# A change to a kernel

A Trainium2 kernel in raw Bass. Each change is traced through the code before it is run; then its result is given, and at the end why.

## The inputs

From the reference program:

~~~python
D_MODEL = 1024
BATCH = 1
SEQ = 256
DEPTH = 2
N_MIXERS = 2
N_EVEN = (DEPTH + 1) // 2
N_ODD = DEPTH // 2
NORM_EPS = 1e-6
RWKV_HEAD_DIM = 64
RWKV_HEADS = D_MODEL // RWKV_HEAD_DIM
LORA_DECAY = 64
LORA_AAA = 64
LORA_MV = 32
LORA_GATE = 160
LNX_EPS = 64e-5
N_SHIFT_MIX = 6
S5_GROUP = 16
S5_GROUPS = D_MODEL // S5_GROUP
S5_STATE = 64
S5_DT_MIN = 1e-3
S5_DT_MAX = 1e-1
S5_EIG_MAX = -1e-4
D_FF = 2816
N_EXPERTS = 8
TOP_K = 2
D_EXPERT = 3584
MOE_BLOCK = 256
kernel_name = 'rwkv7_s5_moe_hybrid'
~~~

The reference program's inputs, by name, type and shape:

~~~text
x: float32 [1, 256, 1024]
norm_mix: float32 [2, 1024]
norm_ffn: float32 [2, 1024]
final_norm: float32 [1024]
rwkv_mu: float32 [1, 6, 1024]
rwkv_w_rkv: float32 [1, 3, 1024, 1024]
rwkv_w0: float32 [1, 1024]
rwkv_w1: float32 [1, 1024, 64]
rwkv_w2: float32 [1, 64, 1024]
rwkv_a0: float32 [1, 1024]
rwkv_a1: float32 [1, 1024, 64]
rwkv_a2: float32 [1, 64, 1024]
rwkv_g1: float32 [1, 1024, 160]
rwkv_g2: float32 [1, 160, 1024]
rwkv_k_k: float32 [1, 1024]
rwkv_k_a: float32 [1, 1024]
rwkv_r_k: float32 [1, 16, 64]
rwkv_lnx_w: float32 [1, 1024]
rwkv_lnx_b: float32 [1, 1024]
rwkv_w_o: float32 [1, 1024, 1024]
rwkv_v0: float32 [0, 1024]
rwkv_v1: float32 [0, 1024, 32]
rwkv_v2: float32 [0, 32, 1024]
s5_lam_re: float32 [1, 64, 64]
s5_lam_im: float32 [1, 64, 64]
s5_log_step: float32 [1, 64]
s5_b_re: float32 [1, 64, 64, 16]
s5_b_im: float32 [1, 64, 64, 16]
s5_c_re: float32 [1, 64, 16, 64]
s5_c_im: float32 [1, 64, 16, 64]
s5_d: float32 [1, 1024]
s5_w_glu: float32 [1, 1024, 2048]
s5_b_glu: float32 [1, 2048]
ffn_gate: float32 [1, 1024, 2816]
ffn_up: float32 [1, 1024, 2816]
ffn_down: float32 [1, 2816, 1024]
moe_router: float32 [1, 1024, 8]
moe_gate: float32 [1, 8, 1024, 3584]
moe_up: float32 [1, 8, 1024, 3584]
moe_down: float32 [1, 8, 3584, 1024]
~~~

## The kernel

This version passes the check below. Parts that the changes do not touch are left out, as marked.

~~~python
from contextlib import ExitStack
import math
import numpy as np
import concourse.bass as bass
from concourse import mybir
F32 = mybir.dt.float32
I32 = mybir.dt.int32
U32 = mybir.dt.uint32
ALU = mybir.AluOpType
ACT = mybir.ActivationFunctionType
F32R = mybir.dt.float32r
AX_X = mybir.AxisListType.X
P = 128
D = 1024
T = 256
KC = D // P
HEADS, HD = 16, 64
FF, FE, NEXP = 2816, 3584, 8
STATES = 64
CH = 64
NORM_EPS, LNX_EPS = 1e-6, 64e-5
DECAY = math.exp(-0.5)
MAGIC = 1.5 * 2.0 ** 23
TWO_PI = 6.283185
# ... lines 25 to 31 stand in the diff
NQ = 4
CHUNKS = T // STEP
FM = FE // P
NP = FM // 2
PAIR_SLOT = (0, 1, 2, 3, 0, 1, 2, 0, 1, 2, 0, 1, 2, 3)
WIDE, NARROW = 3 * D, 2 * D
LEVELS = 6
PARAMS = ["mix0", "mix1", "ffn0", "ffn1", "final", "mu0", "mu1", "mu2", "mu3", "mu4", "mu5", "w0", "a0",
          "k_k", "k_a", "r_k", "ln_w", "ln_b", "s5_d", "glu_a", "glu_b"]
C_ID, C_ONE, C_HEAD, C_M2, C_EYE, C_LVL = 0, 128, 256, 384, 512, 576
# ... lines 42 to 48 left out
SUM = slice(32, 32 + HEADS)
# ... lines 50 to 71 left out
def build(nc, xT, prm_d, con_d, wsq, wffn, wglu, wmoe, lora1_d, lora2_d, s5p_d, s5b_d, s5c_d, rout_d, out_d):
    with ExitStack() as ctx:
        base = 16512
        usable = 229368
        def at(name, shape, dt, off_kb=None, off=None):
            o = base + (int(off_kb * 1024) if off is None else off)
            n = int(np.prod(shape[1:])) * 4
            assert o + n <= usable, (name, o, n)
            return nc.alloc_sbuf_tensor_at(name, shape, dt, offset=o)
        names = {}
        def S(name):
            if name not in names:
# ... lines 84 to 89 stand in the diff
        WLO = at("WLO", [P, 2, WIDE], F32R, 48)
        GLUW = at("GLUW", [P, NGLU, NARROW], F32, 8)
        HT = at("HT", [P, KC, T], F32, 72)
        CON = at("CON", [P, C_END], F32, 80)
        PRM = at("PRM", [P, len(PARAMS) * KC], F32, off=80 * 1024 + C_END * 4)
        NT_OFF = 80 * 1024 + C_END * 4 + len(PARAMS) * KC * 4
        NT = at("NT", [P, T], F32, off=NT_OFF)
        ROUT = at("ROUT", [P, KC, 8], F32, off=NT_OFF + T * 4)
        RG = (NT_OFF + T * 4 + KC * 8 * 4 + 1023) // 1024
# ... lines 99 to 101 left out
        VV = at("VV", [P, KC, T], F32, r(16))
        SG = at("SG", [P, KC, T], F32, r(24))
        AG = at("AG", [P, KC, T], F32, r(32))
        KK = at("KK", [P, KC, T], F32, r(40))
        CS = at("CS", [P, KC, T], F32, r(48))
        WD = at("WD", [P, KC, T], F32, r(56))
        XW = at("XW", [P, KC, T], F32, r(48))
        XA = at("XA", [P, KC, T], F32, r(56))
        XK = at("XK", [P, KC, T], F32, r(64))
# ... lines 111 to 116 stand in the diff
        LORA2 = at("LORA2", [P, 3, D], F32, 57)
        TL = at("TL", [P, T], F32, 69)
        NV = at("NV", [P, T], F32, 69)
        TG = at("TG", [P, 2, T], F32, 70)
        KSQ = at("KSQ", [P, KC, T], F32, r(88))
        KAM = at("KAM", [P, KC, T], F32, r(96))
        T3 = at("T3", [P, KC, T], F32, r(80))
        AR = at("AR", [P, KC, 2, 2, 2, CH], F32, r(64))
        WC = at("WC", [P, KC, 4], F32, off=r(116) * 1024)
# ... lines 126 to 131 left out
        PA = [at(f"PA{n}", [P, 2, 8, 2, CH], F32, o) for n, o in enumerate((48, r(104)))]
# ... lines 133 to 135 left out
        LT = [at(f"LT{n}", [P, NG, 8, CH], F32, r(o)) for n, o in enumerate((56, 16))]
# ... lines 137 to 145 left out
        BD = [at(f"BD{n}", [P, 2, 32, 16], F32, o) for n, o in enumerate((r(0), r(4), r(8)))]
        CD = [at(f"CD{n}", [P, 2, 32, 16], F32, r(o)) for n, o in enumerate((96, 100, 104, 108))]
        BCT = [at(f"BCT{n}", [P, 32, 16], F32, r(o)) for n, o in enumerate((12, 14))]
# ... lines 149 to 152 left out
        BBT = [at(f"BBT{n}", [P, 2, KC, P], F32, r(o)) for n, o in enumerate((80, 104, 96, 56))]
        TAP = [at(f"TAP{n}", [P, 4, STEP, 32], F32, off=80 * 1024 + o * 4) for n, o in enumerate((C_RST, C_M2))]
# ... lines 155 to 176 left out
        EXA = [at(f"EXA{n}", [P, 2, NARROW], F32, o) for n, o in enumerate((r(0), r(16), r(32), 0))]
        EXB = [at(f"EXB{n}", [P, 2, D], F32, o) for n, o in enumerate((r(48), r(100), 16, r(64)))]
        LOA = [at(f"LOA{n}", [P, 2, NARROW], F32R, o) for n, o in enumerate((r(0), r(16), r(32), 0))]
        LOB = [at(f"LOB{n}", [P, 2, D], F32R, o) for n, o in enumerate((r(48), r(100), 16, r(64)))]
        WH = at("WH", [P, 4, WIDE], F32R, 24)
# ... lines 182 to 185 left out
        XTOK = at("XTOK", [P, 2, D], F32, r(72))
# ... lines 187 to 190 left out
        OH = at("OH", [P, D], F32R, r(92))
        OL = at("OL", [P, D], F32R, r(96))
# ... lines 193 to 205 left out
        def prm(name, j=None):
            o = PARAMS.index(name) * KC
            if j is None:
                return PRM[:, o:o + KC].unsqueeze(2).to_broadcast([P, KC, T])
            return PRM[:, o + j:o + j + 1]
        def half(bank, h):
            return PS[:, bank, h * T:(h + 1) * T]
        def flat(ap):
            return ap.rearrange("p a b -> p (a b)")
        def item(n):
            return RING[:, n % NRING, :], S(f"f_in{n % NRING}"), 16 * (n // NRING + 1)
# ... lines 217 to 223 stand in the diff
            return S(f"m{part}_in{slot}"), (b * PAIR_SLOT.count(slot) + turn) * 16
        def slot_before(p):
            return max(x for x in range(p - NP, p) if PAIR_SLOT[x % NP] == PAIR_SLOT[p])
        def after(b, p):
            return (b, p) if p < NP else (b + 1, p - NP)
        ROUNDS = {4: (0, 0), 5: (0, 2), 6: (None, 0), 8: (1, 0), 9: (1, 2), 10: (2, 0), 11: (2, 2), 12: (3, 0), 13: (3, 2)}
        TURNED = (0, 6, 10, 14)
        Y_BANK = (4, 0, 1, 2)
        RG_AT = (None, 0, 2, 1)
        G_BANK = (5, 6, 7, 3)
        W_BANK = (6, 0, 1, 2)
        norm_sum = [half(7, 0)] * 3 + [half(0, 0)] * 2
        halves = (slice(0, KC // 2), slice(KC // 2, KC))
# ... lines 237 to 245 left out
        def _(sp):
            for n, h in enumerate(halves):
# ... lines 248 to 250 left out
            def load(n, src):
                dest, landed, _ = item(n)
                sp.dma_start(dest[:, 0:src.shape[1]], src).then_inc(landed, 16)
            for n in range(NRING):
# ... lines 255 to 259 left out
            for n in range(NRING, NSQ):
                sp.wait_ge(S("used"), n - NRING + 1)
                load(n, wsq[ORDER[n]])
            for t in range(NFFN):
                if t < 2:
                    sp.wait_ge(S("used"), 15)
                else:
                    sp.wait_ge(S("f_alo"), 2 * (t - 1))
                sp.dma_start(FRA[:, t % 2, :], wffn[t][:, 0:NARROW]).then_inc(S(f"fa_in{t % 2}"), 16)
                if t >= 2:
                    sp.wait_ge(S("f_blo"), t - 1)
                sp.dma_start(FRB[:, t % 2, :], wffn[t][:, NARROW:WIDE]).then_inc(S(f"fb_in{t % 2}"), 16)
            sp.wait_ge(S("used"), NSQ + NFFN)
            for t in range(NGLU):
                sp.dma_start(GLUW[:, t, :], wglu[t]).then_inc(glu_in(t)[0], 16)
            def load_a(b, p, ex):
                two = wmoe[bass.ds(ex * FM + 2 * p, 2)].rearrange("e p c -> p e c")
                sp.dma_start(EXA[PAIR_SLOT[p]][:, :, :], two[:, :, 0:NARROW]).then_inc(expert_in("a", b, 2 * p)[0], 16)
            def load_b(b, p, ex):
                two = wmoe[bass.ds(ex * FM + 2 * p, 2)].rearrange("e p c -> p e c")
                sp.dma_start(EXB[PAIR_SLOT[p]][:, :, :], two[:, :, NARROW:WIDE]).then_inc(expert_in("b", b, 2 * p)[0], 16)
            def load_block(b, ex, first=False):
                for p in range(NP + 1):
                    if p < NP:
                        if not first or slot_before(p) >= 0:
# ... lines 285 to 288 left out
                    if p > 0:
                        if not first or slot_before(p - 1) >= 0:
# ... lines 291 to 302 left out
            for n, h in enumerate(halves):
# ... lines 304 to 307 left out
        def _(act):
# ... lines 309 to 313 left out
            for n, h in enumerate(halves):
                act.wait_ge(S(f"x_in{n}"), 16)
                square(0, XX, h)
            root(0)
            def project_out(m, part, dest):
                act.wait_ge(S("used"), 4 * m + part + 1)
                act.activation(flat(dest[:, 2 * part:2 * part + 2, :]), PS[:, part % 2, :], ACT.Copy)\
                   .then_inc(S("sq_out"), 1)
            def sigmoids(dest, name, bank):
# ... lines 323 to 330 stand in the diff
            act.activation(TL[64:128, :], PS[64:128, 2, 0:T], ACT.Copy).then_inc(S("lora_act"), 1)
# ... lines 332 to 340 stand in the diff
            sigmoids(AG, "a0", 4)
            def decays(g):
                pair = slice(2 * g, 2 * g + 2)
                act.wait_ge(S("cs"), 2 * g + 2)
                act.activation(flat(WD[:, pair, :]), flat(CS[:, pair, :]), ACT.Exp, scale=-DECAY).then_inc(S("expd"), 1)
                act.activation(flat(SG[:, pair, :]), flat(SG[:, pair, :]), ACT.Exp, scale=-DECAY).then_inc(S("expd"), 1)
# ... lines 347 to 360 stand in the diff
            for g in range(NG):
                pair = slice(2 * g, 2 * g + 2)
                for n, dest in enumerate((VT, KT, BT)):
                    act.wait_ge(S("t_ps"), 4 * g + n + 1)
                    act.activation(dest[:, pair, :, :].rearrange("p a b c -> p (a b c)"), PS[:, 4 + n, :], ACT.Copy)\
                       .then_inc(S("t_sb"), 1)
                act.wait_ge(S("t_ps"), 4 * g + 4)
                act.activation(PA[g // 2][:, g % 2, :, 1, :], PS[:, 7, :].rearrange("p (a b) -> p a b", b=CH), ACT.Copy)\
                   .then_inc(S("t_sb"), 1)
            for g in range(NG):
                act.wait_ge(S("pv_ps"), g + 1)
                act.activation(PA[g // 2][:, g % 2, :, 0, :], PS[:, g % 2, :].rearrange("p (a b) -> p a b", b=CH), ACT.Copy)\
                   .then_inc(S("pv_sb"), 1)
            for m in range(4 * (LEVELS - 1)):
                act.wait_ge(S("y_ps"), m + 1)
                act.activation(flat(YS[:, m % 4]), PS[:, m % 2, :], ACT.Copy).then_inc(S("y_sb"), 1)
            for g in range(NG):
                act.wait_ge(S("ug_ps"), g + 1)
                act.activation(PA[g // 2][:, g % 2, 0:4, :, :].rearrange("p a b c -> p (a b c)"), PS[:, 0, :], ACT.Copy)\
                   .then_inc(S("ug_act"), 1)
            for c in range(3):
                act.wait_ge(S("c_ps"), c + 1)
                act.activation(flat(SS[:, c]), PS[:, 5 + c, :], ACT.Copy).then_inc(S("s_sb"), 1)
            for g in range(2):
                act.wait_ge(S("yt_ps"), g + 1)
                act.activation(flat(YY[:, 2 * g:2 * g + 2, :]), PS[:, Y_BANK[g], :], ACT.Copy).then_inc(S("yt_act"), 1)
            for g in range(NG):
                pair = slice(2 * g, 2 * g + 2)
# ... lines 389 to 392 left out
            def ffn_hi_a(t, h):
                if h == 0:
                    act.wait_ge(S(f"fa_in{t % 2}"), 16 * (t // 2 + 1))
                cols = slice(h * D, (h + 1) * D)
                act.activation(WHI[:, t % 2, cols], FRA[:, t % 2, cols], ACT.Copy).then_inc(S("f_ahi"), 1)
            def ffn_hi_b(t):
                act.wait_ge(S(f"fb_in{t % 2}"), 16 * (t // 2 + 1))
                act.activation(WHI[:, t % 2, NARROW:WIDE], FRB[:, t % 2, :], ACT.Copy).then_inc(S("f_bhi"), 1)
            for t in range(4):
                act.wait_ge(S("h_out"), t + 1)
                square(1, SQB, slice(2 * t, 2 * t + 2))
            act.wait_ge(S("used"), 16)
# ... lines 405 to 408 left out
            for n in range(4):
                pair = slice(2 * n, 2 * n + 2)
                act.wait_ge(S("n_out"), 8 + 2 * (n + 1))
                act.activation(flat(FH[:, pair, :]), flat(HNF[:, pair, :]), ACT.Copy).then_inc(S("f_hi"), 1)
# ... lines 413 to 421 left out
            def expand(dest, src, m, scale=1.0):
                for h in range(2):
                    own = slice(h * STATES, (h + 1) * STATES)
                    act.activation(dest[own, m, :, 16 * h:16 * h + 16], src[own, m, :, :], ACT.Copy, scale=scale)\
                       .then_inc(S("blk"), 1)
            def turned_back(k, n):
# ... lines 428 to 430 left out
                act.activation(flat(BBT[k][:, n // 2, n % 2 * 4:n % 2 * 4 + 4, :]), PS[:, 3, :], ACT.Copy).then_inc(S("bt_sb"), 1)
            def tap_back(n):
                act.wait_ge(S("bb"), 10)
                act.wait_ge(S("bt_ps"), 4 + n + 1)
                act.activation(TAP[n][:, :, :, :].rearrange("p a b c -> p (a b c)"), PS[:, 3, :], ACT.Copy).then_inc(S("bt_sb"), 1)
            def round_back(t, x):
                if t in ROUNDS:
                    k, n = ROUNDS[t]
                    if k is None:
# ... lines 440 to 442 left out
            def between(t):
# ... lines 444 to 452 left out
                if t in (2, 7, 8, 10):
                    dest, src, ready = {2: (0, 1, 2), 7: (1, 2, 12), 8: (2, 1, 14), 10: (1, 2, 16)}[t]
                    act.wait_ge(S("bb"), ready)
# ... lines 456 to 459 left out
                    for m in range(2):
                        expand(BK[dest], BD[src], m)
# ... lines 462 to 466 left out
                if t in (16, 20):
                    n = (16, 20).index(t)
                    part = slice(NQ * n, NQ * n + NQ)
                    act.wait_ge(S("table"), NQ * (n + 1))
                    for x in (SIN, COS):
                        act.activation(flat(x[:, part, :]), flat(x[:, part, :]), ACT.Sin, scale=TWO_PI).then_inc(S("trig"), 1)
            for t in range(NFFN):
                act.wait_ge(S("f_ps"), t + 1)
                act.activation(FSG[:, t % 2, :], half(t % 3, 0), ACT.Silu).then_inc(S("f_silu"), 1)
                round_back(t, 0)
                if t + 2 < NFFN:
                    ffn_hi_a(t + 2, 0)
                act.wait_ge(S("f_mul"), t + 1)
                act.activation(FHH[:, t % 2, :], FHF[:, t % 2, :], ACT.Copy).then_inc(S("f_hh"), 1)
                if t + 2 < NFFN:
                    ffn_hi_a(t + 2, 1)
                if t + 1 < NFFN:
                    if t >= 1:
                        act.wait_ge(S("used"), NSQ + t)
# ... lines 486 to 488 left out
            for n, h in enumerate(halves):
# ... lines 490 to 495 left out
            def hi_a(b, n):
                act.wait_ge(*expert_in("a", b, n))
                act.activation(WH[:, n % 4, 0:NARROW], EXA[PAIR_SLOT[n // 2]][:, n % 2, :], ACT.Copy).then_inc(S("m_ahi"), 1)
            def hi_b(b, n):
                act.wait_ge(*expert_in("b", b, n))
                act.activation(WH[:, n % 4, NARROW:WIDE], EXB[PAIR_SLOT[n // 2]][:, n % 2, :], ACT.Copy).then_inc(S("m_bhi"), 1)
            for t in range(NGLU):
                act.wait_ge(S("glu_used"), t + 1)
                act.activation(GSG[:, t % 4, :], half(4 + t % 4, 1), ACT.Sigmoid, bias=prm("glu_b", t)).then_inc(S("g_sig"), 1)
                if t < NGLU - 1:
                    act.wait_ge(S("h_out"), 6 + t + 1)
                    square(3, SQG, slice(t, t + 1))
# ... lines 508 to 516 left out
            for b in range(2):
                act.wait_ge(S("xt_ps"), b + 1)
                act.activation(XTOK[:, b, :], flat(PS[:, 1 + 3 * b:3 + 3 * b, :]), ACT.Copy, scale=RT[:, b, 13, 0:1])\
# ... lines 520 to 522 left out
            def gathered(b):
                act.wait_ge(S("xg_ps"), b + 2)
                act.activation(flat(XGH[:, :, :]), flat(PS[:, 5:7, :]), ACT.Copy).then_inc(S("xg_hi"), 1)
# ... lines 526 to 529 left out
            def turned(b, p):
                act.wait_ge(S("ht_ps"), b * NP + p + 1)
                act.activation(flat(MHH[:, :, :]), PS[:, 4, 0:2 * P], ACT.Copy).then_inc(S("m_hh"), 1)
            def step(b, p, first, last):
                fresh = first and p == 0
# ... lines 535 to 539 left out
                if p == 0 and not first:
                    act.wait_ge(S("m_used"), b * NP)
                    act.activation(OH[:, :], flat(PS[:, 2:4, :]), ACT.Copy, scale=GSL[:, 0:1]).then_inc(S("o_hi"), 1)
# ... lines 543 to 550 left out
                if p == 3:
                    act.wait_ge(S("selt_ps"), b + 1)
                    act.activation(SELT[:, :], PS[:, 7, 0:T], ACT.Copy).then_inc(S("selt"), 1)
            def steps(b, first, last):
                for p in range(NP):
                    step(b, p, first, last)
            act.wait_ge(S("xg_ps"), 1)
            act.activation(flat(XGH[:, halves[0], :]), PS[:, 5, :], ACT.Copy).then_inc(S("xg_hi"), 1)
            act.wait_ge(S("xg_ps"), 2)
            act.activation(flat(XGH[:, halves[1], :]), PS[:, 6, :], ACT.Copy).then_inc(S("xg_hi"), 1)
# ... lines 561 to 570 left out
            act.activation(OH[:, :], flat(PS[:, 2:4, :]), ACT.Copy, scale=GSL[:, 0:1]).then_inc(S("o_hi"), 1)
            for n, h in enumerate(halves):
# ... lines 573 to 576 left out
        def _(pe):
            def norm_part(n, sq, part, start, stop, per=1):
                pe.wait_ge(S("sq"), (0, 2, 6, 8, 15)[n] + part + 1)
                for k in range(part * per, part * per + per):
# ... lines 581 to 590 left out
            def products(outs, w, x, ready=None, first=0):
                for h, out in enumerate(outs):
                    for k in range(KC):
                        if ready and h == 0:
                            pe.wait_ge(S(ready), first + k + 1)
                        mm = pe.matmul(out, w[:, h * D + k * P:h * D + (k + 1) * P], x[:, k, :], start=k == 0, stop=k == KC - 1)
                return mm
            def project(m, part, x):
                t = 4 * m + part
                w, landed, value = item(t)
                pe.wait_ge(landed, value)
# ... lines 602 to 609 stand in the diff
                return mm
            def lora_out(rows, bank):
                for j in range(KC):
                    mm = pe.matmul(half(bank + j // 2, j % 2), LORA2[rows, 0, j * P:(j + 1) * P], TL[rows, :],
                                   start=True, stop=True)
                mm.then_inc(S("lora2_mm"), 1)
            for part in range(4):
                project(0, part, XK)
            pe.wait_ge(S("lora_in"), 32)
            pe.wait_ge(S("mixed"), 16)
            lora_in(XW, (0, 64), PS[0:64, 2, 0:T]).then_inc(S("lora_mm"), 1)
            pe.wait_ge(S("mixed"), 24)
            lora_in(XA, (64, 128), PS[64:128, 2, 0:T]).then_inc(S("lora_mm"), 1)
            pe.wait_ge(S("mixed"), 32)
            lora_in(XG, (128, 256), half(3, 0))
# ... lines 625 to 634 stand in the diff
                mm.then_inc(S(done), 1)
            def sums_of_heads(src, bank, done):
                for j in range(KC):
                    mm = pe.matmul(PS[SUM, bank, 0:T], CON[:, C_HSEL + 16 * j:C_HSEL + 16 * j + 16], src[:, j, :],
                                   start=j == 0, stop=j == KC - 1)
                mm.then_inc(S(done), 1)
            def spread(bank, done):
                for j in range(KC):
                    mm = pe.matmul(half(bank + j // 2, j % 2), LORA2[SUM, 2, j * P:(j + 1) * P], NV[SUM, :],
                                   start=True, stop=True)
                mm.then_inc(S(done), 1)
# ... lines 646 to 658 stand in the diff
            project(2, 2, XV)
            project(2, 3, XV)
            rows = (slice(0, CH), slice(CH, P))
            units = [(jj, c2, hh) for jj in range(2) for c2 in range(2) for hh in range(2)]
            def unit_of(jj, c, hh):
                return 4 * jj + c // 2 * 2 + hh
            def local_products(g):
                for n, src in enumerate((AG, KQ)):
                    if g > 0:
                        pe.wait_ge(S("m_sb"), 4 * (g - 1) + 2 * n + 2)
                    for jj in range(2):
                        for c2 in range(2):
                            for odd in range(2):
                                for hh in range(2):
                                    j, c = 2 * g + jj, 2 * c2 + odd
                                    cols = (2 * jj + c2) * P
                                    mm = pe.matmul(PS[rows[odd], 2 * n + hh, cols:cols + P], src[rows[hh], j, c * CH:(c + 1) * CH],
                                                   AR[rows[hh], j, c2, :, 1 - odd, :], start=True, stop=True)
                    mm.then_inc(S("m_ps"), 1)
            def by_token(g):
                for n, src in enumerate((VV, WD, SG)):
                    if g > 0:
                        pe.wait_ge(S("t_sb"), 4 * (g - 1) + n + 1)
                    for jj in range(2):
                        for c2 in range(2):
                            cols = (2 * jj + c2) * P
                            tr = pe.transpose(PS[:, 4 + n, cols:cols + P], src[:, 2 * g + jj, c2 * P:(c2 + 1) * P], ident)
# ... lines 686 to 688 left out
                for jj in range(2):
                    for c2 in range(2):
                        cols = (2 * jj + c2) * P
                        tr = pe.transpose(PS[:, 7, cols:cols + P], flat(AR[:, 2 * g + jj, c2, 0, :, :]), ident)
# ... lines 693 to 758 left out
            def into_states(g):
# ... lines 760 to 764 left out
                for c in range(3):
                    tok, c2 = rows[c % 2], c // 2
                    for jj in range(2):
                        for hh in range(2):
                            j, n, hc = 2 * g + jj, unit_of(jj, c, hh), slice(hh * HD, (hh + 1) * HD)
# ... lines 770 to 779 left out
                for jj in range(2):
                    for c in (1, 2, 3):
                        for hh in range(2):
# ... lines 783 to 786 left out
                            cols = P + (jj if c == 2 else 2 * jj + c // 2) * CH
                            mm = pe.matmul(PS[rows[hh], bank, cols:cols + CH], ug[tok, g % 2, n, 1, :], MB[tok, 1, g, n, :],
# ... lines 789 to 799 left out
            def own_outputs(g, odd):
# ... lines 801 to 811 left out
                for jj in range(2):
                    for c2 in range(2):
                        for hh in range(2):
                            j, c = 2 * g + jj, 2 * c2 + odd
                            n, tok, hc = unit_of(jj, c, hh), rows[odd], slice(hh * HD, (hh + 1) * HD)
# ... lines 817 to 822 left out
            def gates(g):
# ... lines 824 to 827 left out
                for j in (2 * g, 2 * g + 1):
                    out = half(bank, j % 2)
# ... lines 830 to 845 left out
            pe.wait_ge(S("sq_out"), 12)
# ... lines 847 to 884 left out
            def sums_of_pair(g):
                pe.wait_ge(*((S("yt_act"), g + 1) if g < 2 else (S("yt_dve"), g - 1)))
                for j in (2 * g, 2 * g + 1):
                    mm = pe.matmul(half(Y_BANK[g], j % 2), head_ones, YY[:, j, :], start=True, stop=True)
# ... lines 889 to 896 left out
            def spread_pair(g):
                for j in (2 * g, 2 * g + 1):
                    mm = pe.matmul(half(Y_BANK[g], j % 2), LORA2[SUM, 2, j * P:(j + 1) * P], NV[SUM, :], start=True, stop=True)
# ... lines 900 to 910 left out
            for t in range(12, 16):
                w, landed, value = item(t)
                pe.wait_ge(landed, value)
                for h in range(2):
                    for k in range(KC):
# ... lines 916 to 919 left out
                        mm = pe.matmul(half(W_BANK[t - 12], h), w[:, h * D + k * P:h * D + (k + 1) * P], T1[:, k, :],
                                       start=k == 0, stop=k == KC - 1)
                mm.then_inc(S("used"), 1)
# ... lines 923 to 925 left out
            def three(out, w, first, xh, xl, k_count, start, stop, pairs=False):
                mm = None
                for k in range(k_count):
                    if pairs and k % 2 == 0:
                        pe.wait_ge(S("f_lo"), k // 2 + 1)
                    cols = slice(first + k * P, first + (k + 1) * P)
                    wh, wl = WHI[:, w, cols], WLO[:, w, cols]
                    for n, (a, b) in enumerate(((wh, xh(k)), (wh, xl(k)), (wl, xh(k)))):
# ... lines 934 to 936 left out
            def ffn_gate_up(t):
# ... lines 938 to 940 left out
                for h in range(2):
                    if t == 0 and h == 1:
                        pe.wait_ge(S("f_alo"), 2)
                    mm = three(half(t % 3, h), t % 2, h * D, lambda k: FH[:, k, :], lambda k: FL[:, k, :], KC, True, True,
                               t == 0 and h == 0)
                mm.then_inc(S("f_ps"), 1)
            def ffn_down(t):
                pe.wait_ge(S("f_blo"), t + 1)
                pe.wait_ge(S("f_hl"), t + 1)
                for n in range(KC):
                    mm = three(half(4 + n // 2, n % 2), t % 2, NARROW + n * P, lambda k: FHH[:, t % 2, :],
                               lambda k: FHL[:, t % 2, :], 1, t == 0 and n % 2 == 0, True)
                mm.then_inc(S("used"), 1)
            def turn_round(k, n):
# ... lines 955 to 958 left out
                for c in range(4):
                    first = 4 * (n % 2 * 4 + c)
                    tr = pe.transpose(PS[:, 3, c * P:(c + 1) * P], flat(BK[(0, 1, 2, 1)[k]][:, n // 2, first:first + 4, :]), ident)
# ... lines 962 to 972 left out
            def prepare(t, x):
                if t in ROUNDS:
                    k, n = ROUNDS[t]
                    if k is None:
# ... lines 977 to 979 left out
            for t in range(NFFN):
# ... lines 981 to 985 left out
            ffn_down(NFFN - 1)
# ... lines 987 to 989 left out
            strip = lambda q: slice(32 * q, 32 * q + 32)
            def drive(part):
                for cc in range(4):
                    c = 4 * part + cc
                    if part == 0 or cc == 0:
                        pe.wait_ge(S("n_out"), 16 + (c + 1 if part == 0 else KC))
                    for m in range(2):
                        for i in range(STEP):
                            for q in range(NQ):
                                first = m * T + cc * CHUNKS
                                mm = pe.matmul(PS[:, 4 * part + q, first:first + CHUNKS], BBT[STEP - 1 - i][strip(q), m, c, :],
# ... lines 1001 to 1004 left out
            def taps(part):
                for c in range(4 * part, 4 * part + 4):
# ... lines 1007 to 1013 left out
            def read_out(part):
                pe.wait_ge(S("s_prod"), 16 * (part + 1))
                for cc in range(4):
                    c = 4 * part + cc
# ... lines 1018 to 1025 left out
            def glu_part(t, chunks, first):
                for h in range(2):
                    for k in chunks:
                        if t == 0 and h == 0:
                            pe.wait_ge(S("s_y"), k // 2 + 1)
                        mm = pe.matmul(half(4 + t % 4, h), GLUW[:, t, h * D + k * P:h * D + (k + 1) * P], HN[:, k, :],
                                       start=first and h == 0 and k == chunks[0], stop=k == KC - 1, skip_group_check=True)
# ... lines 1033 to 1091 left out
            def gate_up(b, p, turn_of=None):
                pe.wait_ge(S("m_alo"), b * FM + 2 * p + 2)
                for k in range(KC):
# ... lines 1095 to 1098 left out
                    cols = slice(k * T, (k + 1) * T)
                    hi, lo = WH[:, 2 * (p % 2):2 * (p % 2) + 2, cols], LOA[PAIR_SLOT[p]][:, :, cols]
                    for m, (x, w) in enumerate(((XGH, hi), (XGH, lo), (XGL, hi))):
# ... lines 1102 to 1108 left out
            def down(b, p):
                pe.wait_ge(S("m_blo"), b * FM + 2 * p + 2)
                pe.wait_ge(S("m_hl"), b * NP + p + 1)
                for e in range(2):
                    for c in range(2):
                        cols = slice(c * 512, (c + 1) * 512)
                        hi, lo = WH[:, (2 * p + e) % 4, NARROW + c * 512:NARROW + (c + 1) * 512], LOB[PAIR_SLOT[p % NP]][:, e, cols]
                        for m, (x, w) in enumerate(((MHH, hi), (MHH, lo), (MHL, hi))):
# ... lines 1117 to 1136 left out
            def scatter(blocks, part):
                pe.wait_ge(S("o_lo"), blocks)
                if part == 1:
                    pe.wait_ge(S("h_moe"), 2 * blocks + 1)
                for n in range(4 * part, 4 * part + 4):
                    out = half(5 + n // 2 % 2, n % 2)
# ... lines 1143 to 1145 left out
            def block(b, first, last):
                pe.wait_ge(S("xg_lo"), 1 if first else b + 2)
                for p in range(NP):
                    if p > 0:
                        gate_up(b, p, (b, p - 1))
                        if p == 1 and not first:
                            scatter(b, 0)
                        down(b, p - 1)
                        if p == 1 and not first:
                            scatter(b, 1)
                    elif first:
# ... lines 1157 to 1162 left out
                    if p == NP - 2 and not last:
                        if not first:
# ... lines 1165 to 1183 left out
        def _(dve):
# ... lines 1185 to 1187 left out
            def norm(n, gain, dest, between=None, behind=None):
                dve.wait_ge(S("n_sum"), n + 1)
                ts(NT[:, :], norm_sum[n], 1.0 / D, NORM_EPS, ALU.mult, ALU.add).then_inc(S("n_var"), 1)
# ... lines 1191 to 1194 left out
                for j in range(KC):
                    stt(dest[:, j, :], HT[:, j, :], prm(gain, j), NT[:, :], ALU.mult, ALU.mult).then_inc(S("n_out"), 1)
# ... lines 1197 to 1206 left out
            for n, h in enumerate(halves):
                dve.wait_ge(S("n_out"), 4 * n + 4)
                tt(XX[:, h, :], HNP[:, h, 0:T], HNP[:, h, 1:T + 1], ALU.subtract).then_inc(S("xx"), 1)
            def mix(m, dest):
                for j in range(KC):
                    if m == 1 and j % 4 == 0:
                        dve.wait_ge(S("xx"), j // 4 + 1)
                    stt(dest[:, j, :], XX[:, j, :], prm(f"mu{m}", j), HNP[:, j, 1:T + 1], ALU.mult, ALU.add)\
                        .then_inc(S("mixed"), 1)
            def states(g):
                pair = slice(2 * g, 2 * g + 2)
# ... lines 1218 to 1223 left out
            def gated(g):
                pair = slice(2 * g, 2 * g + 2)
                gate = PS[:, G_BANK[g], :].rearrange("p (u t) -> p u t", u=2)
                dve.wait_ge(S("gate_ps"), (2, 3, 4, 1)[g])
                gain = PRM[:, PARAMS.index("ln_w") * KC + 2 * g:PARAMS.index("ln_w") * KC + 2 * g + 2]
                tt(GG[:, pair, :], gate, gain.unsqueeze(2).to_broadcast([P, 2, T]), ALU.mult).then_inc(S("gated"), 1)
                tt(T3[:, pair, :], T3[:, pair, :], gate, ALU.mult).then_inc(S("gated"), 1)
            mix(1, XK)
            mix(3, XW)
            mix(4, XA)
# ... lines 1234 to 1242 stand in the diff
                pair = slice(2 * g, 2 * g + 2)
                dve.tensor_tensor_scan(flat(CS[:, pair, :]), CON[:, C_RST:C_RST + 512], flat(SG[:, pair, :]), 0.0,
# ... lines 1245 to 1250 stand in the diff
            link(stt(flat(KQ[:, :, :]), flat(KAM[:, :, :]), 1.0, flat(KQ[:, :, :]), ALU.add, ALU.mult))
            dve.wait_ge(S("kk_ps"), 1)
# ... lines 1253 to 1261 stand in the diff
            link(tt(flat(AG[:, :, :]), flat(AG[:, :, :]), flat(KK[:, :, :]), ALU.mult))
            dve.wait_ge(S("rk"), 8)
            by_chunk = "p u (c t) -> p (u c) t"
            for g in range(NG):
                pair = slice(2 * g, 2 * g + 2)
                tokens = lambda x: x[:, pair, :].rearrange(by_chunk, t=CH)
                own = lambda x, odd: x[:, pair, :].rearrange("p u (c e t) -> p u c e t", e=2, t=CH)[:, :, :, odd, :]
                last = WC[:, pair, :].rearrange("p u c -> p (u c)").unsqueeze(2).to_broadcast([P, 8, CH])
                dve.wait_ge(S("expd"), 3 * g + 3)
# ... lines 1271 to 1280 left out
            dve.wait_ge(S("kk_ps"), 3)
            dve.wait_ge(S("sq_out"), 12)
# ... lines 1283 to 1286 left out
            dve.wait_ge(S("used"), 12)
            for g in range(NG):
                for n, dest in enumerate((MB, MK)):
                    dve.wait_ge(S("m_ps"), 2 * g + n + 1)
                    for hh in range(2):
                        tt(dest[:, :, g, hh::2, :].rearrange("p k u t -> p u k t"),
# ... lines 1293 to 1306 left out
            for g in range(NG):
                pair = slice(2 * g, 2 * g + 2)
# ... lines 1309 to 1320 left out
            for g in range(NG):
                pair = slice(2 * g, 2 * g + 2)
# ... lines 1323 to 1327 left out
            def scaled(g):
                pair = slice(2 * g, 2 * g + 2)
# ... lines 1330 to 1340 left out
            for g in range(NG):
                pair = slice(2 * g, 2 * g + 2)
# ... lines 1343 to 1347 left out
            for t in range(4):
                dve.wait_ge(S("used"), 12 + t + 1)
                tt(flat(HT[:, 2 * t:2 * t + 2, :]), flat(HT[:, 2 * t:2 * t + 2, :]), PS[:, W_BANK[t], :], ALU.add).then_inc(S("h_out"), 1)
            dve.wait_ge(S("h_out"), 4)
            def ffn_lo_a(t, h):
                dve.wait_ge(S("f_ahi"), 2 * t + h + 1)
                cols = slice(h * D, (h + 1) * D)
                tt(WLO[:, t % 2, cols], FRA[:, t % 2, cols], WHI[:, t % 2, cols].bitcast(F32), ALU.subtract)\
                    .then_inc(S("f_alo"), 1)
            def ffn_lo_b(t):
                dve.wait_ge(S("f_bhi"), t + 1)
                tt(WLO[:, t % 2, NARROW:WIDE], FRB[:, t % 2, :], WHI[:, t % 2, NARROW:WIDE].bitcast(F32), ALU.subtract)\
                    .then_inc(S("f_blo"), 1)
            def input_low(n):
                pair = slice(2 * n, 2 * n + 2)
                dve.wait_ge(S("f_hi"), n + 1)
                tt(flat(FL[:, pair, :]), flat(HNF[:, pair, :]), flat(FH[:, pair, :]).bitcast(F32), ALU.subtract).then_inc(S("f_lo"), 1)
            norm(1, "ffn0", HNF[:, :, :], lambda: ffn_lo_a(0, 0), input_low)
# ... lines 1366 to 1375 left out
            link(ts(q(9), q(3), MAGIC, MAGIC, ALU.add, ALU.subtract))
            tt(q(8), q(3), q(9), ALU.subtract).then_inc(S("p_dve"), 1)
            def parameters():
# ... lines 1379 to 1387 left out
                link(tt(q(14), q(14), q(11), ALU.subtract))
# ... lines 1389 to 1403 left out
                link(tt(q(15), q(15), q(14), ALU.subtract))
# ... lines 1405 to 1408 left out
            def complex_by(dest, src, c_re, c_im):
                u, w = BCT
                for m, op in ((0, ALU.subtract), (1, ALU.add)):
# ... lines 1412 to 1414 left out
                    tt(u[:, :, :], src[:, m], coef(c_re), ALU.mult)
                    link(tt(w[:, :, :], src[:, 1 - m], coef(c_im), ALU.mult))
                    tt(dest[:, m], u[:, :, :], w[:, :, :], op).then_inc(S("bb"), 1)
            def table(n):
                sin, cos = SIN[:, n, :], COS[:, n, :]
                tiles = [(slice(cc * CHUNKS, (cc + 1) * CHUNKS), 16 * (n // NQ) + 4 * cc + n % NQ) for cc in range(4)]
# ... lines 1421 to 1423 left out
                link(ts(cos, cos, MAGIC, None, ALU.subtract))
                for own, j in tiles:
                    stt(SIN[:, n, own], tok, S5T[:, 8, j:j + 1], COS[:, n, own], ALU.mult, ALU.subtract).then_inc(S("t_sin"), 1)
                dve.wait_ge(S("t_sin"), 4 * n + 4)
                link(ts(cos, sin, 0.25, MAGIC, ALU.add, ALU.add))
                link(ts(cos, cos, MAGIC, 0.25, ALU.subtract, ALU.subtract))
                tt(cos, sin, cos, ALU.subtract).then_inc(S("table"), 1)
                dve.wait_ge(S("table"), n + 1)
            def prepare(t):
# ... lines 1433 to 1460 left out
                elif t == 19:
                    dve.wait_ge(S("bt_ps"), 18)
                    for part in range(2):
                        own = MAG[:, NQ * part:NQ * part + NQ, :].rearrange("p q (c n) -> p q c n", c=4)
                        mag = S5T[:, 20, 16 * part:16 * part + 16].rearrange("p (c q) -> p q c", q=NQ)
# ... lines 1466 to 1469 left out
            for t in range(NFFN):
                dve.wait_ge(S("f_silu"), t + 1)
                tt(FHF[:, t % 2, :], FSG[:, t % 2, :], half(t % 3, 1), ALU.mult).then_inc(S("f_mul"), 1)
                if t + 2 < NFFN:
                    ffn_lo_a(t + 2, 0)
                dve.wait_ge(S("f_hh"), t + 1)
                tt(FHL[:, t % 2, :], FHF[:, t % 2, :], FHH[:, t % 2, :].bitcast(F32), ALU.subtract).then_inc(S("f_hl"), 1)
                if t + 2 < NFFN:
                    ffn_lo_a(t + 2, 1)
                if t + 1 < NFFN:
                    ffn_lo_b(t + 1)
                prepare(t)
            dve.wait_ge(S("used"), NSQ + NFFN)
            for n, h in enumerate(halves):
# ... lines 1484 to 1494 left out
            def rotate(n):
# ... lines 1496 to 1499 left out
                tt(SA[:, v, 1, :], SA[:, v, 1, :], SB_[:, v, 0, :], ALU.subtract).then_inc(S("s_rot"), 1)
# ... lines 1501 to 1517 left out
            def lo_a(b, n):
                dve.wait_ge(S("m_ahi"), b * FM + n + 1)
                slot = PAIR_SLOT[n // 2]
                tt(LOA[slot][:, n % 2, :], EXA[slot][:, n % 2, :], WH[:, n % 4, 0:NARROW].bitcast(F32), ALU.subtract)\
                    .then_inc(S("m_alo"), 1)
            def lo_b(b, n):
                dve.wait_ge(S("m_bhi"), b * FM + n + 1)
                slot = PAIR_SLOT[n // 2]
                tt(LOB[slot][:, n % 2, :], EXB[slot][:, n % 2, :], WH[:, n % 4, NARROW:WIDE].bitcast(F32), ALU.subtract)\
                    .then_inc(S("m_blo"), 1)
            for t in range(NGLU):
                dve.wait_ge(S("g_sig"), t + 1)
                stt(GHF[:, t % 4, :], half(4 + t % 4, 0), prm("glu_a", t), GSG[:, t % 4, :], ALU.add, ALU.mult).then_inc(S("g_mul"), 1)
# ... lines 1531 to 1549 left out
            ts(both(12, 1), PS[:, 3, 0:2].rearrange("p (b e) -> p b e", b=2), 1.0 / D, NORM_EPS, ALU.mult, ALU.add)\
# ... lines 1551 to 1559 left out
            link(tt(both(6, 1), RT[:, :, 1, 1:2], both(1, 1), ALU.subtract))
# ... lines 1561 to 1603 left out
            def turned(b, p):
                dve.wait_ge(S("m_hh"), b * NP + p + 1)
                tt(flat(MHL[:, :, :]), PS[:, 4, 0:2 * P], flat(MHH[:, :, :]).bitcast(F32), ALU.subtract).then_inc(S("m_hl"), 1)
            def gathered(b):
                dve.wait_ge(S("xg_hi"), b + 2)
                tt(flat(XGL[:, :, :]), flat(PS[:, 5:7, :]), flat(XGH[:, :, :]).bitcast(F32), ALU.subtract).then_inc(S("xg_lo"), 1)
            def out_low(blocks):
                dve.wait_ge(S("o_hi"), blocks)
                stt(OL[:, :], flat(PS[:, 2:4, :]), GSL[:, 0:1], OH[:, :].bitcast(F32), ALU.mult, ALU.subtract)\
                    .then_inc(S("o_lo"), 1)
            def add(blocks, part):
                h = halves[part]
                dve.wait_ge(S("scat_ps"), 2 * blocks + 1 + part)
                tt(flat(HT[:, h, :]), flat(HT[:, h, :]), flat(PS[:, 5:7, :]), ALU.add).then_inc(S("h_moe"), 1)
            def step(b, p, first, last):
# ... lines 1619 to 1621 left out
                if p == 1 and not first:
# ... lines 1623 to 1626 left out
                if p == 0 and not first:
                    out_low(b)
                if p == 1 and not first:
# ... lines 1630 to 1645 left out
            def steps(b, first, last):
                for p in range(NP):
                    step(b, p, first, last)
                    if p == 5 and first:
# ... lines 1650 to 1652 left out
            tt(flat(XGL[:, halves[0], :]), PS[:, 5, :], flat(XGH[:, halves[0], :]).bitcast(F32), ALU.subtract)\
                .then_inc(S("xg_lo"), 1)
            dve.wait_ge(S("xg_hi"), 2)
            tt(flat(XGL[:, halves[1], :]), PS[:, 6, :], flat(XGH[:, halves[1], :]).bitcast(F32), ALU.subtract)\
# ... lines 1657 to 1672 left out
        def _(pool):
# ... lines 1674 to 1677 left out
            pool.wait_ge(S("used"), 12)
# ... lines 1679 to 1697 left out
            pool.wait_ge(S("used"), NSQ)
# ... lines 1699 to 1701 left out
            pool.wait_ge(S("used"), NSQ + NFFN)
            for n in range(2 * NQ):
# ... lines 1704 to 1712 left out
                tt(PQ[:, q, 0, :], SPC[:, 0, :], SPS[:, 1, :], ALU.subtract).then_inc(S("s_prod"), 1)
                tt(PQ[:, q, 1, :], SPS[:, 0, :], SPC[:, 1, :], ALU.add).then_inc(S("s_prod"), 1)
def kernel(**inputs):
# ... lines 1716 to 1719 left out
    vectors = [g["norm_mix"][0], g["norm_mix"][1], g["norm_ffn"][0], g["norm_ffn"][1], g["final_norm"],
               *g["rwkv_mu"][0], g["rwkv_w0"][0], g["rwkv_a0"][0], g["rwkv_k_k"][0], g["rwkv_k_a"][0],
               g["rwkv_r_k"][0].reshape(D), g["rwkv_lnx_w"][0], g["rwkv_lnx_b"][0], g["s5_d"][0],
               g["s5_b_glu"][0][:D], g["s5_b_glu"][0][D:]]
    def columns(w):
        return w.reshape(KC, P, -1, P).transpose(2, 1, 0, 3).reshape(-1, P, KC * P)
    def ffn_items(gate, up, down):
        return np.concatenate([columns(gate), columns(up), down.reshape(-1, P, D)], axis=2)
    def expert_items(gate, up, down):
        pair = np.stack([columns(gate).reshape(-1, P, KC, P), columns(up).reshape(-1, P, KC, P)], axis=3)
        return np.concatenate([pair.reshape(-1, P, 2 * D), down.reshape(-1, P, D)], axis=2)
# ... lines 1731 to 1733 left out
    lora2 = np.zeros((P, 3, D), np.float32)
    lora2[0:64, 0], lora2[64:128, 0] = g["rwkv_w2"][0], g["rwkv_a2"][0]
    lora2[:, 1], lora2[0:32, 2] = g["rwkv_g2"][0][0:P], g["rwkv_g2"][0][P:]
    lora2[SUM, 2] = np.arange(HEADS)[:, None] == np.arange(D)[None, :] // HD
# ... lines 1738 to 1741 left out
    arrays = {
# ... lines 1743 to 1745 left out
        "wsq": rkvo.reshape(NSQ, 2, P, D).transpose(0, 2, 1, 3).reshape(NSQ, P, 2 * D),
# ... lines 1747 to 1764 left out
    return np.ascontiguousarray(got.transpose(2, 1, 0).reshape(1, T, D))
~~~

## The check

Each version is built for the chip and then run in the instruction-level simulator with its race detector on. The run must end, and the outputs must be finite and agree with the reference within bounds. A version can fail by a data race, a semaphore race, a deadlock, NaN or inf, wrong values, a read of memory that it has not written, or a refusal by the build. The simulator fills memory that was never written with NaN and refuses most reads of bytes that still belong to an earlier tile.

## Change 1, to the kernel above

~~~diff
--- before.py
+++ after.py
@@ -25,7 +25,8 @@
 NSQ = 16
 NFFN = FF // P
 NGLU = 8
-NRING = 6
+NRING = 4
+SPLIT = (4, 5, 6, 7, 8, 9)
 ORDER = (4, 5, 6, 7, 0, 1, 2, 3, *range(8, 16))
 NG = 4
 STEP = 4
@@ -84,6 +85,8 @@
                 names[name] = ctx.enter_context(nc.semaphore(name))
             return names[name]
         RING = at("RING", [P, NRING, NARROW], F32, 0)
+        RLO = at("RLO", [P, NRING, NARROW], F32R, 0)
+        RHI = at("RHI", [P, 2, NARROW], F32R, 32)
         FRA = at("FRA", [P, 2, NARROW], F32, 0)
         FRB = at("FRB", [P, 2, D], F32, 16)
         WHI = at("WHI", [P, 2, WIDE], F32R, 24)
@@ -111,6 +114,10 @@
         XR = at("XR", [P, KC, T], F32, r(72))
         XG = at("XG", [P, KC, T], F32, r(80))
         XV = at("XV", [P, KC, T], F32, r(105))
+        XRH = at("XRH", [P, KC, T], F32R, r(64))
+        XRL = at("XRL", [P, KC, T], F32R, r(72))
+        XVH = at("XVH", [P, KC, T], F32R, r(88))
+        XVL = at("XVL", [P, KC, T], F32R, r(96))
         XX = at("XX", [P, KC, T], F32, r(88))
         HNP = at("HNP", [P, KC, T + 1], F32, r(96))
         LORA1 = at("LORA1", [P, KC, 288], F32, 48)
@@ -217,7 +224,8 @@
         def glu_in(t):
             if t < NRING:
                 return S(f"f_in{t}"), 16 * (len(range(t, NSQ, NRING)) + 1)
-            return S(f"fa_in{t - NRING}"), 16 * (NFFN // 2 + 1)
+            part = "ab"[(t - NRING) // 2]
+            return S(f"f{part}_in{t % 2}"), 16 * (NFFN // 2 + 1)
         def expert_in(part, b, n):
             slot = PAIR_SLOT[n // 2]
             turn = PAIR_SLOT[:n // 2].count(slot) + 1
@@ -323,8 +331,23 @@
                 for j in range(KC):
                     act.activation(dest[:, j, :], half(bank + j // 2, j % 2), ACT.Sigmoid, bias=prm(name, j))\
                        .then_inc(S("sig"), 1)
+            def weight_high(n):
+                t = SPLIT[n]
+                w, landed, value = item(t)
+                act.wait_ge(landed, value)
+                if n >= 2:
+                    act.wait_ge(S("used"), SPLIT[n - 2] + 1)
+                for h in range(2):
+                    cols = slice(h * D, (h + 1) * D)
+                    act.activation(RHI[:, n % 2, cols], w[:, cols], ACT.Copy).then_inc(S("w_hi"), 1)
+            def input_high(dest, src, ready):
+                act.wait_ge(S("mixed"), ready)
+                for h in halves:
+                    act.activation(flat(dest[:, h, :]), flat(src[:, h, :]), ACT.Copy).then_inc(S("x_hi"), 1)
             for part in range(4):
                 project_out(0, part, KQ)
+            input_high(XRH, XR, 40)
+            weight_high(0)
             act.wait_ge(S("lora_mm"), 1)
             act.activation(TL[0:64, :], PS[0:64, 2, 0:T], ACT.Tanh).then_inc(S("lora_act"), 1)
             act.wait_ge(S("lora_mm"), 2)
@@ -332,9 +355,11 @@
             act.wait_ge(S("lora_mm"), 3)
             act.activation(TG[:, 0, :], half(3, 0), ACT.Sigmoid).then_inc(S("lora_act"), 1)
             act.activation(TG[0:32, 1, :], PS[0:32, 3, T:2 * T], ACT.Sigmoid).then_inc(S("lora_act"), 1)
+            weight_high(1)
             act.wait_ge(S("lora2_mm"), 1)
             sigmoids(SG, "w0", 4)
             project_out(1, 0, RR)
+            weight_high(2)
             act.wait_ge(S("kk"), 1)
             act.activation(flat(KSQ[:, :, :]), flat(KK[:, :, :]), ACT.Square).then_inc(S("kk_act"), 1)
             act.wait_ge(S("lora2_mm"), 2)
@@ -347,14 +372,19 @@
                 act.wait_ge(S("expd"), 3 * g + 2)
                 act.activation(flat(CS[:, pair, :]), flat(CS[:, pair, :]), ACT.Exp, scale=DECAY).then_inc(S("expd"), 1)
             project_out(1, 1, RR)
+            weight_high(3)
             for g in range(2):
                 decays(g)
             act.wait_ge(S("kk"), 2)
             act.activation(NV[SUM, :], NV[SUM, :], ACT.Sqrt).then_inc(S("kk_act"), 1)
+            act.wait_ge(S("kk_ps"), 1)
+            input_high(XVH, XV, 48)
             project_out(1, 2, RR)
+            weight_high(4)
             for g in range(2, 4):
                 decays(g)
             project_out(1, 3, RR)
+            weight_high(5)
             for part in range(4):
                 project_out(2, part, VV)
             act.wait_ge(S("used"), 12)
@@ -602,8 +632,22 @@
                 if t >= 2:
                     pe.wait_ge(S("sq_out"), t - 1)
                 first = {0: 0, 1: 32, 2: 40}[m]
-                products((half(part % 2, 0), half(part % 2, 1)), w, x, "mixed" if part == 0 else None, first)\
+                products((half(part % 2, 0), half(part % 2, 1)), w, x, "mixed" if t == 0 else None, first)\
                     .then_inc(S("used"), 1)
+            def project_split(n, xh, xl, input_at=None):
+                t = SPLIT[n]
+                if t >= 2:
+                    pe.wait_ge(S("sq_out"), t - 1)
+                for h in range(2):
+                    pe.wait_ge(S("w_lo"), 2 * n + h + 1)
+                    for k in range(KC):
+                        if input_at is not None and h == 0 and k % 4 == 0:
+                            pe.wait_ge(S("x_lo"), input_at + k // 4 + 1)
+                        cols = slice(h * D + k * P, h * D + (k + 1) * P)
+                        hi, lo = RHI[:, n % 2, cols], RLO[:, t % NRING, cols]
+                        for m, (w, x) in enumerate(((hi, xh), (lo, xh), (hi, xl))):
+                            mm = pe.matmul(half(t % 2, h), w, x[:, k, :], start=k == 0 and m == 0, stop=k == KC - 1 and m == 2)
+                mm.then_inc(S("used"), 1)
             def lora_in(x, cols, out):
                 for k in range(KC):
                     mm = pe.matmul(out, LORA1[:, k, cols[0]:cols[1]], x[:, k, :], start=k == 0, stop=k == KC - 1)
@@ -625,10 +669,10 @@
             lora_in(XG, (256, 288), PS[0:32, 3, T:2 * T]).then_inc(S("lora_mm"), 1)
             pe.wait_ge(S("lora_act"), 2)
             lora_out(slice(0, 64), 4)
-            project(1, 0, XR)
+            project_split(0, XRH, XRL, 0)
             pe.wait_ge(S("sig"), 8)
             lora_out(slice(64, 128), 4)
-            project(1, 1, XR)
+            project_split(1, XRH, XRL)
             def head_sums(src, bank, done):
                 for j in range(KC):
                     mm = pe.matmul(half(bank + j // 2, j % 2), head_ones, src[:, j, :], start=True, stop=True)
@@ -646,13 +690,13 @@
             pe.wait_ge(S("tables_in"), 16)
             pe.wait_ge(S("kk_act"), 1)
             sums_of_heads(KSQ, 2, "kk_ps")
-            project(1, 2, XR)
+            project_split(2, XRH, XRL)
             pe.wait_ge(S("sig"), 16)
             pe.wait_ge(S("kk"), 3)
             spread(4, "kk_ps")
-            project(1, 3, XR)
-            project(2, 0, XV)
-            project(2, 1, XV)
+            project_split(3, XRH, XRL)
+            project_split(4, XVH, XVL, 2)
+            project_split(5, XVH, XVL)
             pe.wait_ge(S("rk"), 8)
             pe.wait_ge(S("kk"), 4)
             head_sums(T3, 4, "kk_ps")
@@ -1234,9 +1278,24 @@
             mix(5, XG)
             mix(0, XR)
             mix(2, XV)
+            def weight_low(n):
+                t = SPLIT[n]
+                for h in range(2):
+                    cols = slice(h * D, (h + 1) * D)
+                    dve.wait_ge(S("w_hi"), 2 * n + h + 1)
+                    tt(RLO[:, t % NRING, cols], RING[:, t % NRING, cols], RHI[:, n % 2, cols].bitcast(F32), ALU.subtract)\
+                        .then_inc(S("w_lo"), 1)
+            def input_low(dest, src, high, first):
+                for n, h in enumerate(halves):
+                    dve.wait_ge(S("x_hi"), first + n + 1)
+                    tt(flat(dest[:, h, :]), flat(src[:, h, :]), flat(high[:, h, :]).bitcast(F32), ALU.subtract)\
+                        .then_inc(S("x_lo"), 1)
             dve.wait_ge(S("mixed"), 48)
             dve.wait_ge(S("sq_out"), 4)
             tt(KK[:, :, :], KQ[:, :, :], prm("k_k"), ALU.mult).then_inc(S("kk"), 1)
+            input_low(XRL, XR, XRH, 0)
+            weight_low(0)
+            weight_low(1)
             dve.wait_ge(S("tables_in"), 16)
             dve.wait_ge(S("sig"), 8)
             for g in range(NG):
@@ -1245,6 +1304,7 @@
                                        ALU.mult, ALU.add).then_inc(S("cs"), 1)
                 dve.wait_ge(S("cs"), 2 * g + 1)
                 tt(flat(SG[:, pair, :]), flat(CS[:, pair, :]), flat(SG[:, pair, :]), ALU.subtract).then_inc(S("cs"), 1)
+            weight_low(2)
             dve.wait_ge(S("sig"), 16)
             link(stt(KAM[:, :, :], AG[:, :, :], -1.0, prm("k_a"), ALU.add, ALU.mult))
             dve.wait_ge(S("kk"), 1)
@@ -1253,9 +1313,13 @@
             ts(NV[SUM, :], PS[SUM, 2, 0:T], 1e-24, None, ALU.max).then_inc(S("kk"), 1)
             dve.wait_ge(S("kk_act"), 2)
             dve.reciprocal(NV[SUM, :], NV[SUM, :]).then_inc(S("kk"), 1)
+            weight_low(3)
+            input_low(XVL, XV, XVH, 2)
             dve.wait_ge(S("kk_ps"), 2)
             tt(flat(KK[:, :, :]), flat(KK[:, :, :]), banks4, ALU.mult).then_inc(S("kk"), 1)
+            weight_low(4)
             dve.wait_ge(S("sq_out"), 8)
+            weight_low(5)
             for j in range(KC):
                 stt(T3[:, j, :], RR[:, j, :], prm("r_k", j), KQ[:, j, :], ALU.mult, ALU.mult).then_inc(S("rk"), 1)
             dve.wait_ge(S("kk"), 4)
~~~

### Trace

1. The hunks, in order.
- Constants: `NRING` goes from 6 to 4, and `SPLIT = (4..9)` is added.
- Buffers: `RLO` (F32R) at 0, over `RING`; `RHI` [P,2,2048] at 32 KiB.
- Buffers: `XRH` r(64), `XRL` r(72), `XVH` r(88), `XVL` r(96), all F32R.
- `glu_in`: items past `NRING` now use fa_in0/1 and fb_in0/1.
- ACT: `weight_high` (`w_hi`) and `input_high` (`x_hi`) are defined, and six weight and two input calls are placed.
- PE: `project` waits on `mixed` only at t == 0; `project_split` is added for items 4..9, banks 0 and 1.
- DVE: `weight_low` (`w_lo`) and `input_low` (`x_lo`) are defined and placed.

2. Space. `RING` is now 4 × 8 KiB, 0..32. `RHI` is 2 × 8 KiB, 32..48. `LORA1` starts at 48, so the parts abut exactly. The old ring also filled 0..48, so nothing grows.

3. Ring counters. `load` uses `item(n)`: slot n % 4, value 16·(n//4+1). Item 4 goes to slot 0 after `used` ≥ 1, value 32. Item 8 goes to slot 0 after `used` ≥ 5, value 48. Item 15 goes to slot 3 after `used` ≥ 12, value 64. Each reload follows the use of the item four earlier, so each slot semaphore has one DMA in flight. The Trainium skill's DMA page warns about two in flight on one semaphore; that does not arise. Lines 255-259, inside the preload part, are left out.

4. Does the FFN load at `used` ≥ 15 overwrite a live slot? FRA covers 0..16 and FRB 16..24, that is slots 0..2 with items 12, 13, 14, all finished at 15. Item 15 is in slot 3, 24..32. `WHI` at 24..48 is written after ACT's `used` 16. `RHI` is last read by item 9, `used` 10. Closed.

5. `glu_in`. For t = 0..3: four ring loads each, value 16·5 = 80. For t = 4..7: `"ab"[(t-4)//2]` gives a, a, b, b with parity 0, 1, 0, 1. NFFN = 22, so 11 loads per parity on both fa and fb, and the value is 16·12 = 192. The GLU loads are issued after `used` = 38, by which time every FFN wait on those semaphores has passed. Each gets one extra DMA. Closed.

6. ACT writes of `XRH` at r(64), over `XK`. The last readers are `project(0, 0..3)`. ACT has waited `used` ≥ 4 in `project_out(0, 3, KQ)`, then `mixed` ≥ 40 (mix order 1,3,4,5,0: XR is the fifth, 33..40). XR is complete and XK is dead.

7. `XRL` overwrites XR in place. DVE waits `x_hi` 1, then 2, per half; each half's ACT read is complete by its increment. Nothing else reads XR: all four R projections are now split. `XRL` and `XRH` are later covered by `AR` (r(64)..r(80)), written after `rk` 8, which follows DVE's `sq_out` 8. ACT's eighth `sq_out` follows `used` 8, the last split of R. Closed.

8. `XVH` at r(88) lies over XX and `KSQ`. XX is read by DVE mixes, complete at `mixed` 48; `KSQ` is read by `sums_of_heads(KSQ, 2, "kk_ps")`. ACT waits `kk_ps` 1 and `mixed` 48. `XVL` at r(96) lies over HNP (8224 bytes, ending 32 bytes past r(104); XV begins at r(105)) and `KAM`. `KAM` is read by the `KQ` line, which is wrapped in `link` and earlier on DVE. No later printed line reads `KAM`.

9. Who overwrites r(88)..r(104) before `used` 10? DVE's printed writes before `used` 12 go to T3 (r(80)..r(88)), KK and AG. Lines 1271-1280 are left out. The operands then consumed by PE are AG, KQ, VV, WD, SG and AR; all with printed places lie outside this range. ACT's VT, KT, BT writes follow `t_ps`, which PE signals after the splits in its order. No conflict is shown.

10. Weight slots. `weight_high(2)` rewrites `RHI` slot 0 after `used` ≥ 5 (item 4 done); n = 3 after 6; n = 4 after 7; n = 5 after 8. DVE's read of the same slot precedes `w_lo`, which PE awaits for both halves before `used`, so that reader is covered too. `RLO` rewrites `RING` in place after ACT's read (`w_hi`), and DMA landing reaches DVE through ACT's `landed` wait. PE's reads precede the reload. Closed.

11. Deadlock, first part. ACT gives `x_hi` 2 and `w_hi` 2, then lora, then `w_hi` 4 (item 5, loaded after `used` 2). DVE after `kk` 1 gives `x_lo` 2 and `w_lo` 4. PE split 0 waits `sq_out` 3, `w_lo` 1, 2 and `x_lo` 1, 2: all available. ACT's `project_out(1, 0)` then passes at `used` 5, and `weight_high(2)` too.

12. Deadlock, middle. DVE runs the `cs` loop on `sig` 8, then `weight_low(2)` on `w_hi` 6, which ACT gave before needing `cs`. PE split 1 needs `w_lo` 4; PE then needs `kk_act` 1 and gives `kk_ps` 1. ACT passes `used` 6, `weight_high(3)`, `decays` 0 and 1, then waits `kk` 2. DVE gives `kk` 2 after `sig` 16 and `kk_ps` 1; neither needs ACT past that wait. Sqrt then gives `kk_act` 2, DVE gives `kk` 3, and ACT gives `x_hi` 4. DVE's `weight_low(3)` uses `w_hi` 8, already given.

13. Deadlock, end. PE split 2 needs `w_lo` 6, then `spread` needs `kk` 3, so `used` 7 comes without `x_lo` 4. ACT gives `w_hi` 10 after `used` 7. PE split 3 needs `w_lo` 8, giving `used` 8; ACT gives `sq_out` 8 and `w_hi` 12 (item 9 loaded after `used` 6). DVE: `kk_ps` 2, `w_lo` 10, `sq_out` 8, `w_lo` 12, `rk`. PE splits 4 and 5 need `x_lo` 3, 4 and `w_lo` 9..12. No cycle.

14. The removed `mixed` wait. `project(2, 2, XV)` now has no direct wait, but PE passed `x_lo` 4 in split 4, which DVE gives after its `mixed` 48 wait. XV itself is not overwritten. Ordered.

15. Arithmetic and banks. hi·xh + lo·xh + hi·xl is a three-product sum. `start` falls at k = 0, m = 0 for each half; h = 0 is finished before h = 1 clears the bank's bits, and the PSUM page says only bits are cleared, not data. Bank t % 2 is guarded by `sq_out` ≥ t-1. All four operands are F32R, written as F32R.

16. Names. DVE's `input_low` is defined again later with another signature, but both early calls come before that definition and `norm(1, ...)` after it. `w_hi`, `w_lo`, `x_hi`, `x_lo` have one incrementing engine each in the printed lines.

17. Weighing. No fault is found on the printed lines. The riskiest new access is `XVL`/`XVH` over `KAM`/`KSQ`, closed by the linked `KQ` line and by `act.wait_ge(S("kk_ps"), 1)`. The remaining doubt is in left-out lines that might touch r(88)..r(104) or depend on `NRING`. The forecast is a pass.

Verdict before the run: it passes the check (chance of passing: 87 in 100).

### Result

The version passed the check. It also gave the right result on a Trainium2 chip.

## Why change 1 passed

A near version failed with a semaphore race:

~~~text
SemaphoreRace: PE (I-8437) waits for semaphore $111 fa_in0 >= 192, which can be met by SP (I-322) (incremented it to 192) and also by SP (I-324) (incremented it to 208): on hardware the wait may pass after either.
~~~

From that version to this one:

~~~diff
--- before.py
+++ after.py
@@ -225,5 +225,6 @@
             if t < NRING:
                 return S(f"f_in{t}"), 16 * (len(range(t, NSQ, NRING)) + 1)
-            return S(f"fa_in{t % 2}"), 16 * (NFFN // 2 + (t - NRING) // 2 + 1)
+            part = "ab"[(t - NRING) // 2]
+            return S(f"f{part}_in{t % 2}"), 16 * (NFFN // 2 + 1)
         def expert_in(part, b, n):
             slot = PAIR_SLOT[n // 2]
~~~

The weak spot is the semaphore count that follows from `NRING = 4`. Only GLU items 0 to 3 reuse ring semaphores now, so four items (4 to 7) need others; with `NRING = 6` only items 6 and 7 did.

The line that keeps it right is `part = "ab"[(t - NRING) // 2]`. It sends items 4 and 5 to fa_in0 and fa_in1, and 6 and 7 to fb_in0 and fb_in1. Each of these has 11 FFN loads (176), then one GLU load, so 192 can be reached by one DMA only.

The near version put items 4 and 6 both on fa_in0, waiting for 192 and 208. SP issues the GLU loads in a loop with no wait between them. The message shows exactly that: PE's wait for 192 can be met by SP (I-322) or (I-324), likely items 4 and 6.

The rule comes from the message, and the Trainium skill's DMA page agrees: with two DMAs in flight on one semaphore, a threshold can pass before the first has fully landed, because the later one's engine increments fill the count.

The new overlays hold through `act.wait_ge(S("kk_ps"), 1)` for `XVH` over `KSQ`, and DVE order with `link` for `XVL` over `KAM`.

The trace in hindsight. The forecast was right. Step 5 decided the point the near version failed on: it recounted 80 for items 0 to 3 and 192 for items 4 to 7, one extra DMA per semaphore, which the code confirms. Steps 11 to 13 close the handshake between ACT, DVE and PE, and their counts recompute. Step 9's list of DVE writes is too short, though this is harmless: among others it omits `weight_low`'s writes to `RLO` (0..32 KiB) and the write to `KAM` at r(96), which comes before `XVL` in DVE order. 

Step 17 named the `XVL`/`XVH` overlay as riskiest, not the semaphores. Step 3 left the preload lines open, steps 7 and 9 rested partly on left-out lines (the writes of `AR`, and any write to r(88)..r(104)), and step 17 kept that doubt; the passing run settles these for the checker, and the correct chip run agrees.

To carry over. When a ring shrinks and leftover loads borrow other semaphores, list for each semaphore every DMA that can be in flight together, and where unordered loads are waited for one by one, as here, give each its own semaphore instead of successive counts on one.
